# A change to a kernel

A Trainium2 kernel in Tile for eight cores. Each change is traced through the code before it is run; then its result is given, and at the end why.

## The inputs

From the reference program:

~~~python
D_MODEL = 1024
BATCH = 1
SEQ = 512
DEPTH = 1
PLE_DIM = 256
ROPE_THETA = 500000.0
EPS = 1e-6
NEG_INF = -1e30
MIX_WIDTH = D_MODEL
MLA_V_DIM = 64
MLA_NOPE_DIM = 64
MLA_ROPE_DIM = 32
MLA_QK_DIM = MLA_NOPE_DIM + MLA_ROPE_DIM
MLA_WIDTH = MIX_WIDTH // 2
MLA_HEADS = MLA_WIDTH // MLA_V_DIM
MLA_Q_RANK = 3 * D_MODEL // 8
MLA_KV_RANK = 4 * MLA_V_DIM
Q_BLOCK = 128
DIL_HEAD_DIM = 64
DIL_WIDTH = MIX_WIDTH - MLA_WIDTH
DIL_HEADS = DIL_WIDTH // DIL_HEAD_DIM
DIL_ROT_DIM = DIL_HEAD_DIM // 4
DIL_PATTERNS = ((128, 1), (512, 4), (2048, 16))
IN_SPLITS = (MLA_Q_RANK, MLA_KV_RANK, MLA_ROPE_DIM, DIL_WIDTH, DIL_WIDTH, DIL_WIDTH)
IN_WIDTH = sum(IN_SPLITS)
PEER_KEYS = 128
PEER_EXPERTS = PEER_KEYS * PEER_KEYS
PEER_HEADS = 8
PEER_QDIM = 128
PEER_HALF = PEER_QDIM // 2
PEER_TOPK = 16
PEER_CHUNK = 128
kernel_name = "hybrid_mla_dilswa_peer_encoder"
_first_inputs = setup_float32
_narrow_inputs = setup_float32
~~~

The reference program's inputs, by name, type and shape, before any split over the cores:

~~~text
x: bfloat16 [1, 512, 1024]
p: bfloat16 [1, 1, 512, 256]
g_mix: bfloat16 [1, 1024]
w_in: bfloat16 [1, 1024, 2208]
g_cq: bfloat16 [1, 384]
w_uq: bfloat16 [1, 384, 768]
g_ckv: bfloat16 [1, 256]
w_ukv: bfloat16 [1, 256, 1024]
g_out_mla: bfloat16 [1, 512]
g_out_dil: bfloat16 [1, 512]
w_out: bfloat16 [1, 1024, 1024]
g_ffn: bfloat16 [1, 1024]
w_peer_q: bfloat16 [1, 1024, 1024]
peer_keys1: bfloat16 [1, 128, 64]
peer_keys2: bfloat16 [1, 128, 64]
peer_u: bfloat16 [1, 16384, 1024]
peer_v: bfloat16 [1, 16384, 1024]
g_ple: bfloat16 [1, 1024]
w_ple_gate: bfloat16 [1, 1024, 1024]
w_ple_proj: bfloat16 [1, 256, 1024]
g_final: bfloat16 [1024]
~~~

## The kernel

This version passes the check below. Parts that the changes do not touch are left out, as marked.

~~~python
import numpy as np
import ml_dtypes
import concourse.bass as bass
from concourse import mybir
BF = mybir.dt.bfloat16
HF = mybir.dt.float16
F32 = mybir.dt.float32
I32 = mybir.dt.int32
ACT = mybir.ActivationFunctionType
ALU = mybir.AluOpType
AX = mybir.AxisListType
EPS = 1e-6
ALL = ("core_a", "core_b", "hbm")
GROUPS = [list(range(8))]
NEG = -30000.0
def input_shard_spec():
    return {
        "x": (None, ALL, None),
        "w_uq": (None, None, ALL),
        "w_ukv": (None, None, ALL),
        "w_peer_q": (None, None, ALL),
        "peer_u": (None, ALL, None),
        "peer_v": (None, ALL, None),
        "p": (None, None, ALL, None),
    }
def _mult(d):
    d = np.abs(d)
    c = (d <= 64).astype(np.float32)
    c += ((d % 4 == 0) & (d <= 256)).astype(np.float32)
    c += (d % 16 == 0).astype(np.float32)
    return c
def _rope_t(seq, rot):
    inv = 500000.0 ** (-np.arange(0, rot, 2, dtype=np.float32) / rot)
    ang = (np.arange(seq, dtype=np.float32)[:, None] * inv[None, :].astype(np.float32)).T
    c, s = np.cos(ang), np.sin(ang)
    return np.concatenate([c, c], 0), np.concatenate([-s, s], 0)
def kernel(tc, ins, outs):
# ... lines 38 to 41 left out
    def pack(parts):
        cols, offs, o = [], {}, 0
        for nm, a in parts:
            a = np.ascontiguousarray(a).view(np.uint16).reshape(128, -1)
            cols.append(a)
            offs[nm] = (o, o + a.shape[1])
            o += a.shape[1]
        return np.concatenate(cols, 1).view(bf), offs, o
# ... lines 50 to 73 left out
    NCAND = code.size
    sel = (pidx[:, None] % 16 == np.arange(16)[None, :]).astype(bf)
    cc_, offc, ncol = pack([("code", np.tile(code.astype(np.int32), (128, 1))),
# ... lines 77 to 82 left out
    with (tc.sbuf_pool(name="cst", bufs=1) as cp, tc.psum_pool(name="psum", bufs=1) as pp,
          tc.manual_schedule(engines=order)):
        nc.scalar.preload_act_table_set("natural_log_exp_and_others")
        SYNC = mybir.DependencyInfo(mybir.DependencyClass.Sync, mybir.DependencyReason.SCHED_ONLY)
        def ps(shape, dt, tag, name):
            return pp.tile(shape, dt, tag=tag, bufs={"mm": 4, "tr": 2, "u": 2}[tag], name=name)
        uT = cp.tile([128, 16, 8, 128], BF, name="uT")
        vsb = cp.tile([128, 16, 1024], BF, name="vsb")
        wq = cp.tile([128, 8, 128], BF, name="wq")
        wpl = cp.tile([128, 8, 1024], BF, name="wpl")
        cat = cp.tile([128, na], BF, name="cat")
        cct = cp.tile([128, ncol], BF, name="cct")
        gmix = cp.tile([128, 8], F32, name="gmix")
        gcol = cp.tile([128, 37], F32, name="gcol")
        hT = cp.tile([128, 8, 64], F32, name="hT")
        xnT = cp.tile([128, 8, 64], HF, name="xnT")
        pproj = cp.tile([128, 8, 64], F32, name="pproj")
        halves = cp.tile([128, 128], BF, name="halves")
        ones = cp.tile([128, 128], BF, name="ones")
        iotaM = cp.tile([128, 128, 16], BF, name="iotaM")
        iotai = cp.tile([128, 128], I32, name="iotai")
        iotar = cp.tile([128, 16, 16], BF, name="iotar")
        epst = cp.tile([128, 4], F32, name="epst")
        one = cp.tile([128, 1], F32, name="one")
        nc.vector.memset(one[:], 1.0)
        EPSC = {1024: 0, 384: 1, 256: 2, 512: 3}
        for n, c in EPSC.items():
            nc.vector.memset(epst[:, c:c + 1], n * EPS)
        def a_(nm, dt=BF):
            o0, o1 = offa[nm]
            return cat[:, o0:o1].bitcast(dt) if dt != BF else cat[:, o0:o1]
        def c_(nm, dt=BF):
            o0, o1 = offc[nm]
            return cct[:, o0:o1].bitcast(dt) if dt != BF else cct[:, o0:o1]
        def stat_r(dst, parts, n, ssp, nm):
            for i, (lh, a) in enumerate(parts):
                nc.tensor.matmul(ssp, lhsT=lh, rhs=a, start=(i == 0), stop=(i == len(parts) - 1))
            nc.scalar.activation(dst, ssp, ACT.Ln, bias=epst[:, EPSC[n]:EPSC[n] + 1])
            nc.scalar.activation(dst, dst, ACT.Exp, scale=-0.5)
        def bc(ap, k):
            return ap.unsqueeze(1).broadcast_to([128, k, ap.shape[-1]])
        def gb(cols, t):
            return cols.unsqueeze(2).broadcast_to([128, cols.shape[-1], t])
        with tc.sbuf_pool(name="front", bufs=1) as fp:
            xo = fp.tile([64, 1024], BF, name="xo")
            nc.sync.dma_start(out=xo[:], in_=x[0, :, :])
            growa = fp.tile([8, 128], BF, name="growa")
            nc.scalar.dma_start(out=growa[:], in_=ins["g_mix"][0, :].rearrange("(k p) -> k p", p=128))
            growc = fp.tile([5, 128], BF, name="growc")
            for o0, o1, nm in ((0, 3, "g_cq"), (3, 5, "g_ckv")):
                nc.scalar.dma_start(out=growc[o0:o1, :], in_=ins[nm][0, :].rearrange("(k p) -> k p", p=128))
            nc.sync.dma_start(out=cat[:], in_=ca_d[:, :])
            wc = fp.tile([128, 8, 672], BF, name="wc")
# ... lines 136 to 139 left out
            wd = fp.tile([128, 8, 192], BF, name="wd")
# ... lines 141 to 144 left out
            ropeo_t = fp.tile([96, 128], F32, name="ropeo_t")
            nc.scalar.dma_start(out=ropeo_t[64:96, :], in_=ropeo_d[bass.ds(pid, 1), :, :].rearrange("a p c -> (a p) c"))
            grow = fp.tile([32, 128], BF, name="grow")
            G_FFN, G_PLE, G_FIN, G_CQ, G_CKV, G_OUT = 0, 8, 16, 24, 27, 29
            bg = []
            def bload(o, i):
                d = nc.sync.dma_start(out=o, in_=i)
                if len(bg) >= 4:
                    tc.add_manual_dep(d.ins, bg[-4].ins.name, SYNC, reason="few loads in flight")
                bg.append(d)
            def gload(o, nm, p):
                nc.sync.dma_start(out=o, in_=(ins[nm][0, :] if nm != "g_final" else ins[nm][:]).rearrange(
                    "(k p) -> k p", p=p))
            cbt = fp.tile([128, nb], BF, name="cbt")
            dcs = fp.tile([128, 2, 512], HF, name="dcs")
            rms = fp.tile([96, 2, 512], HF, name="rms")
# ... lines 161 to 165 left out
            tbneg = fp.tile([128, nb], BF, name="tbneg")
            bload(tbneg[:], cn_d[:, :])
            wcl.append(bg[-1])
            wuq = fp.tile([128, 3, 96], BF, name="wuq")
            bload(wuq[:], ins["w_uq"][0, :, :].rearrange("(k p) c -> p k c", p=128))
            wcl.append(bg[-1])
            wur = fp.tile([128, 3, 96], BF, name="wur")
            nc.vector.memset(wur[:, :, 0:64], 0.0)
            wukv = fp.tile([128, 2, 128], BF, name="wukv")
            bload(wukv[:], ins["w_ukv"][0, :, :].rearrange("(k p) c -> p k c", p=128))
# ... lines 176 to 178 left out
            gload(grow[0:8, :], "g_ffn", 128)
            gload(grow[8:16, :], "g_ple", 128)
            gload(grow[16:24, :], "g_final", 128)
            wout = fp.tile([128, 8, 1024], BF, name="wout")
            pu, pv = ins["peer_u"], ins["peer_v"]
            def load_u(e):
                bload(vsb[:, e, :], pu[0, 128 * e:128 * e + 128, :])
            load_u(0)
            load_u(1)
            bload(cbt[:], cb_d[:, :])
            load_u(2)
            load_u(3)
            after_c = len(bg)
            for e in range(4, 11):
                load_u(e)
            for hf in range(2):
                for r4 in range(2):
                    b0 = 512 * hf + 256 * r4
                    bload(wout[64 * hf:64 * hf + 64, 4 * r4:4 * r4 + 4, :],
                          ins["w_out"][0, b0:b0 + 256, :].rearrange("(r p) f -> p r f", p=64))
            after_o = len(bg)
            for e in range(11, 16):
                load_u(e)
            kk = cp.tile([128, 128], BF, name="kk")
            bload(kk[:, 0:64], ins["peer_keys1"][0, :, :])
            bload(kk[:, 64:128], ins["peer_keys2"][0, :, :])
            bload(wq[:], ins["w_peer_q"][0, :, :].rearrange("(k p) c -> p k c", p=128))
            po = cp.tile([64, 256], BF, name="po")
            bload(po[:], ins["p"][0, 0, :, :])
            wpr = cp.tile([128, 2, 1024], BF, name="wpr")
            bload(wpr[:], ins["w_ple_proj"][0, :, :].rearrange("(k p) c -> p k c", p=128))
            bload(cct[:], cc_d[:, :])
            bg_o = len(bg)
            identh, ident = a_("identh", HF), a_("ident")
            identf = cp.tile([128, 128], F32, name="identf")
            nc.vector.memset(ones[:], 1.0)
            nc.vector.memset(halves[:], 0.0)
            nc.vector.memset(halves[0:64, 0:64], 1.0)
            nc.vector.memset(halves[64:128, 64:128], 1.0)
            dum = fp.tile([128, 512], BF, name="dum")
            nc.gpsimd.memset(dum[:], 0.0)
            def warm(n, tag="u"):
                w = ps([128, 512], F32, tag, f"warm{len(warmed)}")
                warmed.append(w)
                for _ in range(n):
                    nc.tensor.matmul(w[:], lhsT=ones[:], rhs=dum[:], start=True, stop=True)
            warmed = []
            csend = fp.tile([128, 6, 64], HF, name="csend")
            nc.vector.memset(csend[:, 5, :], 0.0)
            vd = fp.tile([128, 4, 128], HF, name="vd")
            nc.vector.memset(vd[:, :, 0:64], 1.0)
            vm = fp.tile([128, 4, 128], HF, name="vm")
            nc.vector.memset(vm[:, :, 64:128], 1.0)
            gps = ps([128, 8], BF, "u", "gpsa")
            nc.tensor.transpose(gps[:], growa[:], ident[0:8, 0:8])
            nc.vector.tensor_scalar(gmix[:], gps[:], 32.0, None, ALU.mult)
            tp = ps([128, 8, 64], BF, "tr", "tp_xo")
            for k in range(8):
                nc.tensor.transpose(tp[:, k, :], xo[:, 128 * k:128 * k + 128], ident[0:64, 0:64])
            sq = fp.tile([128, 8, 64], BF, tag="sq", bufs=2, name="sq0")
            xraw = fp.tile([128, 8, 64], BF, name="xraw")
            nc.vector.tensor_copy(xraw[:], tp[:])
            nc.vector.tensor_tensor(sq[:], xraw[:], xraw[:], ALU.mult)
            xg = fp.tile([128, 8, 64], F32, tag="xg", bufs=2, name="xg0")
            nc.vector.tensor_tensor(xg[:], xraw[:], gb(gmix[:], 64), ALU.mult)
            r0 = fp.tile([128, 64], F32, name="r0")
            ssp = ps([128, 64], F32, "u", "ss0")
            stat_r(r0[:], [(ones[:], sq[:, k, :]) for k in range(8)], 1024, ssp[:], "0")
            xoT = fp.tile([128, 8, 64], HF, name="xoT")
            X0 = cp.tile([128, 8, 8, 64], HF, name="X0", tag="XT")
            for n in range(2):
                ks = slice(4 * n, 4 * n + 4)
                xodone = nc.vector.tensor_tensor(xoT[:, ks, :], xg[:, ks, :], bc(r0[:], 4), ALU.mult)
                with tc.collective(replica_groups=GROUPS, shared_outs=[X0[:, ks, :, :]], sems=1, stream="xo"[n]) as cc:
                    inc = cc.remote_dma_broadcast_einops(
                        X0[:, ks, :, :], xoT[:, ks, :], remote_sem=cc.sems[0], repeat="R p k f -> S p k R f")
                    cc.wait_inc(cc.sems[0], inc, acquire=[X0[:, ks, :, :]])
            for d in wcl[2:]:
                tc.add_manual_dep(d.ins, xodone.ins.name, SYNC, reason="behind the broadcast of x")
            gpc = ps([128, 37], BF, "u", "gpsc")
            nc.tensor.transpose(gpc[:, 0:5], growc[:], ident[0:5, 0:5])
            warm(10)
            nc.gpsimd.iota(iotaM[:], pattern=[[1, 128], [0, 16]], base=0, channel_multiplier=0,
                           allow_small_or_imprecise_dtypes=True)
            nc.gpsimd.iota(iotai[:], pattern=[[1, 128]], base=0, channel_multiplier=0)
            nc.gpsimd.iota(iotar[:], pattern=[[1, 16], [0, 16]], base=0, channel_multiplier=0,
                           allow_small_or_imprecise_dtypes=True)
            t1 = cbt[:]
            for o0, o1, n in ((24, 27, 384), (27, 29, 256)):
                nc.vector.tensor_scalar(gcol[:, o0:o1], gpc[:, o0 - 24:o1 - 24], float(n) ** 0.5, None, ALU.mult)
            nc.vector.tensor_copy(wur[:, :, 64:80], wuq[:, :, 80:96])
            nc.vector.tensor_copy(wur[:, :, 80:96], wuq[:, :, 64:80])
            osend = fp.tile([128, 512], HF, name="osend")
            class Head:
                pass
            def head(masked, nm):
                hd = Head()
                hd.masked, hd.nm = masked, nm
                hd.PT = fp.tile([128, 4, 4, 128], HF, name="PT" + nm)
                hd.P, hd.d, hd.O = {}, {}, {}
                return hd
            def score(hd, i):
                S = ps([128, 512], F32, "mm", f"S{hd.nm}{i}")
                nc.tensor.matmul(S[:], lhsT=hd.q[:, 128 * i:128 * i + 128], rhs=hd.k[:, :], start=True,
                                 stop=not hd.masked)
                if hd.masked:
                    nc.tensor.matmul(S[:], lhsT=ident, rhs=tbneg[:, 128 * (3 - i):128 * (3 - i) + 512],
                                     start=False, stop=True)
                exps(hd, i, S)
            def exps(hd, i, S):
                m = fp.tile([128, 1], F32, tag="m", name=f"m{hd.nm}{i}", bufs=4)
                nc.vector.tensor_reduce(m[:], S[:], AX.X, ALU.max, negate=True)
                P = fp.tile([128, 512], HF, tag="P", name=f"P{hd.nm}{i}", bufs=4)
                if hd.masked:
                    nc.scalar.activation(P[:], S[:], ACT.Exp, bias=m[:])
                else:
                    d = fp.tile([128, 1], F32, tag="d", name=f"d{hd.nm}{i}", bufs=4)
                    nc.scalar.activation(P[:], S[:], ACT.Exp, bias=m[:], accum_out=d[:])
                    hd.d[i] = d
                hd.P[i] = P
            def scale(hd, i):
                d, P = hd.d[i], hd.P[i]
                nc.vector.reciprocal(d[:], d[:])
                nc.vector.tensor_scalar(P[:], P[:], d[:], None, ALU.mult)
            def turn(hd, i):
                pt = ps([128, 4, 128], HF, "tr", f"pt{hd.nm}{i}")
                for kt in range(4):
                    nc.tensor.transpose(pt[:, 3 - kt, :], hd.P[i][:, 128 * kt:128 * kt + 128], identh)
                if hd.masked:
                    nc.vector.tensor_tensor(
                        hd.PT[:, :, i, :], pt[:],
                        t1[:, 128 * i:128 * i + 512].rearrange("p (a b) -> p a b", a=4), ALU.mult)
                elif i % 2 == 0:
                    nc.scalar.copy(hd.PT[:, :, i, :], pt[:])
                else:
                    nc.vector.tensor_copy(hd.PT[:, :, i, :], pt[:])
            def gather(hd, i):
                if i % 2 == 0:
                    hd.O[i // 2] = ps([128, 2, 128], F32, "u", f"O{hd.nm}{i}")
                for kt in range(4):
                    nc.tensor.matmul(hd.O[i // 2][:, i % 2, :], lhsT=hd.v[:, kt, :], rhs=hd.PT[:, 3 - kt, i, :],
                                     start=(kt == 0), stop=(kt == 3))
            def denom(hd, osl, dsl):
                hd.rec = fp.tile([128, 2, 256], F32, name="rec" + hd.nm, tag="r" + hd.nm)
                for n in range(2):
                    nc.scalar.activation(hd.rec[osl, n, :].rearrange("p (a b) -> p a b", a=2), hd.O[n][dsl, :, :], ACT.Ln)
                nc.scalar.activation(hd.rec[osl, :, :], hd.rec[osl, :, :], ACT.Exp, scale=-1.0)
            def settle(hd, osl):
                for n in range(2):
                    nc.vector.tensor_tensor(
                        osend[osl, 256 * n:256 * n + 256].rearrange("p (a b) -> p a b", a=2), hd.O[n][osl, :, :],
                        hd.rec[osl, n, :].rearrange("p (a b) -> p a b", a=2), ALU.mult)
            def turn_u(e, act=False):
                tpu = ps([128, 8, 128], BF, "u", f"tpu{e}")
                for k in range(8):
                    nc.tensor.transpose(tpu[:, k, :], vsb[:, e, 128 * k:128 * k + 128], ident)
                if act:
                    nc.scalar.copy(uT[:, e, :, :], tpu[:])
                else:
                    nc.vector.tensor_scalar(uT[:, e, :, :].bitcast(I32), tpu[:].bitcast(I32), 0, None, ALU.bitwise_or)
            D, M = head(True, "d"), head(False, "m")
            D.v, M.v = vd, vm
            qkp = ps([128, 512], F32, "mm", "qkp")
            for k in range(8):
                nc.tensor.matmul(qkp[:], lhsT=wd[:, k, 0:128], rhs=X0[:, k, :, :].rearrange("p a b -> p (a b)"),
                                 start=(k == 0), stop=(k == 7))
            qks = fp.tile([128, 512], HF, name="qks")
            nc.scalar.copy(qks[:], qkp[:])
            vps = ps([128, 4, 64], F32, "mm", "vdps")
            def vproj(i):
                for k in range(8):
                    nc.tensor.matmul(vps[:, i, :], lhsT=X0[:, k, 2 * i:2 * i + 2, :].rearrange("p a b -> p (a b)"),
                                     rhs=wd[:, k, 128:192], start=(k == 0), stop=(k == 7))
            vproj(0)
            qkr = ps([128, 512], F32, "mm", "qkr")
            nc.tensor.matmul(qkr[:], lhsT=a_("pd", HF), rhs=qks[:], start=True, stop=True)
            ra = fp.tile([128, 512], HF, tag="ra", name="ra_d")
            rb = fp.tile([128, 512], HF, tag="rb", name="rb_d")
            nc.vector.tensor_tensor(ra[:], qks[:], dcs[:, 0, :], ALU.mult)
            nc.vector.tensor_tensor(rb[:], qkr[:], dcs[:, 1, :], ALU.mult)
            D.q = fp.tile([64, 512], HF, name="qdT")
            D.k = fp.tile([64, 512], HF, name="kdT")
            nc.vector.tensor_tensor(D.k[:], ra[64:128, :], rb[64:128, :], ALU.add)
            nc.vector.tensor_tensor(D.q[:], ra[0:64, :], rb[0:64, :], ALU.add)
            ct = ps([128, 6, 64], F32, "mm", "ct")
            for c in (5, 0, 1, 2, 3, 4):
                for k in range(8):
                    if c < 5:
                        nc.tensor.matmul(ct[:, c, :], lhsT=wc[:, k, 128 * c:128 * c + 128], rhs=xoT[:, k, :],
                                         start=(k == 0), stop=(k == 7))
                    else:
                        nc.tensor.matmul(ct[0:96, c, :], lhsT=wc[:, k, 576:672], rhs=xoT[:, k, :],
                                         start=(k == 0), stop=(k == 7))
            def mla_qk():
                qmp = ps([96, 512], F32, "mm", "qmp")
                qmr = ps([96, 512], F32, "mm", "qmr")
                for w, o in ((wuq, qmp), (wur, qmr)):
                    for k in range(3):
                        nc.tensor.matmul(o[:], lhsT=w[:, k, :], rhs=C[:, k, :, :].rearrange("p a b -> p (a b)"),
                                         start=(k == 0), stop=(k == 2))
                M.q = fp.tile([96, 512], HF, name="qmT")
                M.k = fp.tile([96, 512], HF, name="kmT")
                ram = fp.tile([128, 512], HF, name="ra_m", tag="rm")
                rbm = fp.tile([128, 512], HF, name="rb_m", tag="rmb")
                nc.vector.tensor_tensor(ram[64:96, :], qmp[64:96, :], rms[64:96, 0, :], ALU.mult)
                nc.scalar.mul(M.q[0:64, :], qmp[0:64, :], 96.0 ** -0.5)
                nc.vector.tensor_tensor(rbm[64:96, :], qmr[64:96, :], rms[64:96, 1, :], ALU.mult)
                kps = ps([64, 512], F32, "mm", "kps")
                for k in range(2):
                    nc.tensor.matmul(kps[:], lhsT=wukv[:, k, 0:64],
                                     rhs=C[:, 3 + k, :, :].rearrange("p a b -> p (a b)"), start=(k == 0), stop=(k == 1))
                nc.vector.tensor_tensor(M.q[64:96, :], ram[64:96, :], rbm[64:96, :], ALU.add)
                nc.scalar.copy(M.k[0:64, :], kps[:])
                nc.vector.tensor_copy(M.k[64:96, :].rearrange("p (a b) -> p a b", a=8), C[64:96, 5, :, :])
            def mla_v():
                vpm = ps([128, 4, 64], F32, "tr", "vmps")
                for i in range(4):
                    for k in range(2):
                        nc.tensor.matmul(vpm[:, i, :],
                                         lhsT=C[:, 3 + k, 2 * i:2 * i + 2, :].rearrange("p a b -> p (a b)"),
                                         rhs=wukv[:, k, 64:128], start=(k == 0), stop=(k == 1))
                nc.scalar.copy(vm[:, :, 0:64], vpm[:])
            sqc = fp.tile([128, 5, 64], BF, name="sqc")
            nc.scalar.activation(sqc[:], ct[:, 0:5, :], ACT.Square)
            krs = fp.tile([96, 64], HF, name="krs")
            nc.scalar.copy(krs[64:96, :], ct[64:96, 5, :])
            lo, hi = slice(0, 64), slice(64, 128)
            cg = fp.tile([128, 8, 64], F32, tag="xg", bufs=2, name="cg")
            nc.vector.tensor_tensor(cg[:, 0:5, :], ct[:, 0:5, :], gb(gcol[:, G_CQ:G_CQ + 5], 64), ALU.mult)
            vproj(1)
            rc = fp.tile([128, 2, 64], F32, name="rc")
# ... lines 410 to 412 left out
                    nc.tensor.matmul(ssc[:, i, :], lhsT=ones[:], rhs=sqc[:, k, :], start=(k == ks[0]), stop=(k == ks[-1]))
            for i, n in ((0, 384), (1, 256)):
                nc.scalar.activation(rc[:, i, :], ssc[:, i, :], ACT.Ln, bias=epst[:, EPSC[n]:EPSC[n] + 1])
            nc.scalar.activation(rc[:], rc[:], ACT.Exp, scale=-0.5)
            krp = ps([96, 64], F32, "tr", "krp")
            pmh = a_("pm", HF)
            nc.tensor.matmul(krp[:], lhsT=pmh[64:96, :], rhs=krs[64:96, :], start=True, stop=True)
            kra = fp.tile([96, 128], F32, name="kra")
            nc.vector.tensor_tensor(kra[64:96, 0:64], krs[64:96, :], ropeo_t[64:96, 0:64], ALU.mult)
            nc.vector.tensor_tensor(kra[64:96, 64:128], krp[64:96, :], ropeo_t[64:96, 64:128], ALU.mult)
            C = fp.tile([128, 6, 8, 64], HF, name="C")
            def send_c(ks, st):
                with tc.collective(replica_groups=GROUPS, shared_outs=[C[:, ks, :, :]], sems=1, stream=st) as cc:
                    inc = cc.remote_dma_broadcast_einops(
                        C[:, ks, :, :], csend[:, ks, :], remote_sem=cc.sems[0], repeat="R p k f -> S p k R f")
                    cc.wait_inc(cc.sems[0], inc, acquire=[C[:, ks, :, :]])
            nc.vector.tensor_tensor(csend[:, 0:3, :], cg[:, 0:3, :], bc(rc[:, 0, :], 3), ALU.mult)
            send_c(slice(0, 3), "c")
            nc.vector.tensor_tensor(csend[64:96, 5, :], kra[64:96, 0:64], kra[64:96, 64:128], ALU.add)
            csdone = nc.vector.tensor_tensor(csend[:, 3:5, :], cg[:, 3:5, :], bc(rc[:, 1, :], 2), ALU.mult)
            send_c(slice(3, 6), "e")
            for d in bg[after_c:after_o]:
                tc.add_manual_dep(d.ins, csdone.ins.name, SYNC, reason="behind the broadcast of c")
            score(D, 0)
            vproj(2)
            vproj(3)
            nc.scalar.copy(vd[:, :, 64:128], vps[:])
            score(D, 1)
            score(D, 2)
            turn(D, 0)
            score(D, 3)
            turn(D, 1)
            turn_u(0)
            turn(D, 2)
            turn_u(1, True)
            gather(D, 0)
            turn(D, 3)
            gather(D, 1)
            mla_qk()
            gather(D, 2)
            gather(D, 3)
            score(M, 0)
            score(M, 1)
            denom(D, hi, lo)
            score(M, 2)
            scale(M, 0)
            score(M, 3)
            mla_v()
            warm(1, "mm")
            scale(M, 1)
            turn(M, 0)
            warm(2, "mm")
            scale(M, 2)
            turn(M, 1)
            scale(M, 3)
            settle(D, hi)
            gather(M, 0)
            turn(M, 2)
            gather(M, 1)
            warm(1, "mm")
            turn(M, 3)
            gather(M, 2)
            nc.scalar.copy(osend[0:64, 0:256], M.O[0][0:64, :, :].rearrange("p a b -> p (a b)"))
            gather(M, 3)
            osdone = nc.vector.tensor_copy(osend[0:64, 256:512], M.O[1][0:64, :, :].rearrange("p a b -> p (a b)"))
            for d in bg[after_o:bg_o]:
                tc.add_manual_dep(d.ins, osdone.ins.name, SYNC, reason="behind the exchange of o")
            orecv = fp.tile([128, 8, 64], HF, name="orecv")
            with tc.collective(replica_groups=GROUPS, shared_outs=[orecv[:]], sems=1, stream="o") as cc:
                inc = cc.remote_dma_broadcast_einops(
                    orecv[:], osend[:].rearrange("p (s f) -> p s f", s=8), remote_sem=cc.sems[0],
                    rearrange="R p S f -> S p R f")
                cc.wait_inc(cc.sems[0], inc, acquire=[orecv[:]])
            gps2 = ps([128, 32], BF, "u", "gpsb")
            nc.tensor.transpose(gps2[:], grow[:], ident[0:32, 0:32])
            for o0, o1, p0, n in ((0, 24, 0, 1024), (29, 37, 24, 512)):
                nc.vector.tensor_scalar(gcol[:, o0:o1], gps2[:, p0:p0 + o1 - o0], float(n) ** 0.5, None, ALU.mult)
            nc.gpsimd.tensor_copy(identf[:], ident)
            turn_u(2)
            turn_u(3, True)
            warm(3)
            sqo = fp.tile([128, 8, 64], BF, tag="sq", bufs=2, name="sqo")
            nc.vector.tensor_tensor(sqo[:], orecv[:], orecv[:], ALU.mult)
            og = fp.tile([128, 8, 64], F32, tag="xg", bufs=2, name="og")
            nc.vector.tensor_tensor(og[:], orecv[:], gb(gcol[:, G_OUT:G_OUT + 8], 64), ALU.mult)
            ro = fp.tile([128, 64], F32, name="ro")
            sso = ps([128, 64], F32, "tr", "sso")
            stat_r(ro[:], [(halves[:], sqo[:, k, :]) for k in range(8)], 512, sso[:], "o")
            mx = fp.tile([128, 8, 64], HF, name="mx")
            for n in range(2):
                ks = slice(4 * n, 4 * n + 4)
                nc.vector.tensor_tensor(mx[:, ks, :], og[:, ks, :], bc(ro[:], 4), ALU.mult)
            turn_u(4, True)
            turn_u(5)
            turn_u(6, True)
            sqh = fp.tile([128, 8, 64], BF, tag="sq", bufs=2, name="sqh")
            hg = fp.tile([128, 8, 64], F32, tag="xg", bufs=2, name="hg")
            ssh = ps([128, 64], F32, "tr", "ssh")
            for n in range(2):
                ch = slice(4 * n, 4 * n + 4)
                hp = ps([128, 4, 64], F32, "mm", f"hp{n}")
                for c in range(4):
                    d0 = 128 * (4 * n + c)
                    for r in range(8):
                        nc.tensor.matmul(hp[:, c, :], lhsT=wout[:, r, d0:d0 + 128], rhs=mx[:, r, :],
                                         start=(r == 0), stop=(r == 7))
                nc.vector.tensor_tensor(hT[:, ch, :], hp[:], xraw[:, ch, :], ALU.add)
                nc.scalar.activation(sqh[:, ch, :], hT[:, ch, :], ACT.Square)
                nc.vector.tensor_tensor(hg[:, ch, :], hT[:, ch, :], gb(gcol[:, G_FFN + 4 * n:G_FFN + 4 * n + 4], 64),
                                        ALU.mult)
            rh = fp.tile([128, 64], F32, name="rh")
            stat_r(rh[:], [(ones[:], sqh[:, k, :]) for k in range(8)], 1024, ssh[:], "h")
            XT = cp.tile([128, 8, 8, 64], HF, name="XT", tag="XT")
            with tc.collective(replica_groups=GROUPS, shared_outs=[XT[:]], sems=2, stream="x") as cc:
                incs = []
                for n in range(2):
                    ks = slice(4 * n, 4 * n + 4)
                    nc.vector.tensor_tensor(xnT[:, ks, :], hg[:, ks, :], bc(rh[:], 4), ALU.mult)
                    incs.append(cc.remote_dma_broadcast_einops(
                        XT[:, :, ks, :], xnT[:, ks, :], remote_sem=cc.sems[n], repeat="R p k f -> S p R k f"))
                for n in range(2):
                    cc.wait_inc(cc.sems[n], incs[n], acquire=[XT[:, :, 4 * n:4 * n + 4, :]])
        with tc.sbuf_pool(name="peer", bufs=1, reuse_waits="tile") as qp:
            A = qp.tile([128, 16, 4, 8, 16], BF, name="A", tag="A")
            aps = {}
            def first(e, ks=range(8)):
                if ks[0] == 0:
                    aps[e] = ps([128, 512], F32, "mm", f"ap{e}")
                ap = aps[e]
                for k in ks:
                    nc.tensor.matmul(ap[:], lhsT=uT[:, e, k, :], rhs=XT[:, :, k, :], start=(k == 0), stop=(k == 7))
                if ks[-1] < 7:
                    return
                nc.scalar.activation(A[:, e, :, :, :].rearrange("p j r t -> p r j t"),
                                     ap[:].rearrange("p (r j t) -> p r j t", r=8, j=4), ACT.Gelu)
            Grs, oh = {}, {}
            pix = qp.tile([128, 3, 64], BF, name="pix")
            Grt = [qp.tile([128, 8, 16, 16], BF, name=f"Gr{j}") for j in range(4)]
            yrt = {j: qp.tile([128, 1024], BF, name=f"yr{j}", tag="yr", bufs=2) for j in range(2)}
            def open_buffers():
                nc.vector.memset(pix[:, 0, 0:1], 0.0)
                for j in range(4):
                    nc.vector.memset(Grt[j][:, 0, 0, 0:1], 0.0)
                for j in range(2):
                    nc.vector.memset(yrt[j][:, 0:1], 0.0)
            def onehot(j):
                o1 = qp.tile([128, 128, 16], BF, tag="o1", name=f"o1_{j}", bufs=2)
                o2 = qp.tile([128, 128, 16], BF, tag="o2", name=f"o2_{j}", bufs=2)
                def pb(s):
                    return pix[:, s, 16 * j:16 * j + 16].unsqueeze(1).broadcast_to([128, 128, 16])
                nc.vector.tensor_tensor(o2[:], iotaM[:], pb(1), ALU.is_equal)
                nc.vector.tensor_tensor(o1[:], iotaM[:], pb(0), ALU.is_equal)
                nc.vector.tensor_tensor(o1[:], o1[:], pb(2), ALU.mult)
                oh[j] = (o1, o2)
            def gates(j):
                o1, o2 = oh[j]
                Gs = qp.tile([128, 128, 16], BF, tag="Gs", name=f"Gs{j}", bufs=2)
                for t4 in range(4):
                    gp = ps([128, 4, 128], F32, ("tr", "u")[t4 % 2], f"gp{j}{t4}")
                    for t in range(4):
                        nc.tensor.matmul(gp[:, t, :], lhsT=o2[:, :, 4 * t4 + t], rhs=o1[:, :, 4 * t4 + t],
                                         start=True, stop=True)
                    nc.scalar.copy(Gs[:, :, 4 * t4:4 * t4 + 4].rearrange("p i t -> p t i"), gp[:])
                Gr = Grt[j]
# ... lines 577 to 582 left out
            def weigh(j):
                for e2 in range(2):
                    es = slice(8 * e2, 8 * e2 + 8)
                    nc.vector.tensor_tensor(A[:, es, j, :, :], A[:, es, j, :, :],
                                            Grs[j][:, :, es, :].rearrange("p r e t -> p e r t"), ALU.mult)
            yrs = {}
            ybs = {}
            def second(j, n):
                if n == 0:
                    ybs[j] = qp.tile([128, 1024], BF, tag="yb", name=f"yb{j}", bufs=2)
                yb = ybs[j]
                yp = ps([128, 512], F32, "mm", f"yp{j}{n}")
                for e in range(16):
                    nc.tensor.matmul(yp[:], lhsT=A[:, e, j, :, :].rearrange("p r t -> p (r t)"),
                                     rhs=vsb[:, e, 512 * n:512 * n + 512], start=(e == 0), stop=(e == 15))
                nc.scalar.copy(yb[:, 512 * n:512 * n + 512], yp[:])
                if n == 0:
                    return
                yr = yrt[j] if j < 2 else qp.tile([128, 1024], BF, name=f"yr{j}", tag="yr", bufs=2)
                with tc.collective(replica_groups=GROUPS, shared_outs=[yr[:]], sems=1, stream=f"y{j % 2}") as cc:
                    inc = cc.remote_dma_broadcast_einops(
                        yr[:], yb[:], remote_sem=cc.sems[0], rearrange="R (S a) f -> S (R a) f")
                    cc.wait_inc(cc.sems[0], inc, acquire=[yr[:]])
                yrs[j] = yr
            sqy = qp.tile([128, 8, 64], BF, name="sqy")
            hgy = qp.tile([128, 8, 64], BF, name="hgy")
            ry = qp.tile([128, 64], F32, name="ry")
            def collect(j):
                js = slice(16 * j, 16 * j + 16)
                yr = yrs[j]
                yt = ps([128, 8, 16], F32, "u", f"yt{j}")
                for c in range(8):
                    nc.tensor.matmul(yt[:, c, :], lhsT=yr[:, 128 * c:128 * c + 128], rhs=c_("sel"), start=True, stop=True)
                nc.vector.tensor_tensor(hT[:, :, js], yt[:], hT[:, :, js], ALU.add)
                nc.vector.tensor_tensor(sqy[:, :, js], hT[:, :, js], hT[:, :, js], ALU.mult)
                nc.vector.tensor_tensor(hgy[:, :, js], hT[:, :, js], gb(gcol[:, G_PLE:G_PLE + 8], 16), ALU.mult)
            def finish_(j):
                js = slice(16 * j, 16 * j + 16)
                ssy = ps([128, 16], F32, "u", f"ssy{j}")
                stat_r(ry[:, js], [(ones[:], sqy[:, k, js]) for k in range(8)], 1024, ssy[:], f"y{j}")
            tp = ps([128, 2, 64], BF, "tr", "tp_p")
            for k in range(2):
                nc.tensor.transpose(tp[:, k, :], po[:, 128 * k:128 * k + 128], ident[0:64, 0:64])
            pT = cp.tile([128, 2, 64], BF, name="pT")
            nc.vector.tensor_copy(pT[:], tp[:])
            for e in range(7, 13):
                turn_u(e, e % 3 == 2)
                if e == 9:
                    open_buffers()
            kblk = qp.tile([128, 256], BF, name="kblk")
            nc.vector.memset(kblk[:], 0.0)
            tpkk = ps([128, 128], BF, "u", "tpkk")
            nc.tensor.transpose(tpkk[:], kk[:], ident)
            nc.vector.tensor_copy(kblk[0:64, 0:128], tpkk[0:64, :])
            nc.vector.tensor_copy(kblk[64:128, 128:256], tpkk[64:128, :])
            qps = ps([128, 512], F32, "mm", "qps")
            for ks in (range(4), range(4, 8)):
                for k in ks:
                    q_last = nc.tensor.matmul(qps[:], lhsT=wq[:, k, :], rhs=XT[:, :, k, :], start=(k == 0), stop=(k == 7))
                if ks[0] == 0:
                    q_first = q_last
                    turn_u(13)
                    first(0, ks)
                    turn_u(14, True)
                    turn_u(15)
                    pj = ps([128, 8, 64], F32, "tr", "pj")
                    for c in range(8):
                        for k in range(2):
                            nc.tensor.matmul(pj[:, c, :], lhsT=wpr[:, k, 128 * c:128 * c + 128], rhs=pT[:, k, :],
                                             start=(k == 0), stop=(k == 1))
                    nc.scalar.preload_act_table_set("gelu_and_others")
                    nc.scalar.mul(pproj[:], pj[:], 0.5)
                    first_late = len(bg)
                    for e in range(0, 16, 2):
                        bload(vsb[:, e:e + 2, :], pv[0, 128 * e:128 * e + 256, :].rearrange("(e p) d -> p e d", p=128))
                    for q in range(4):
                        bload(wpl[:, 2 * q:2 * q + 2, :],
                              ins["w_ple_gate"][0, 256 * q:256 * q + 256, :].rearrange("(k p) c -> p k c", p=128))
                    for d in bg[first_late:]:
                        tc.add_manual_dep(d.ins, q_first.ins.name, SYNC, reason="behind the broadcast of h")
            qsb = qp.tile([128, 512], HF, name="qsb")
            nc.vector.tensor_copy(qsb[:], qps[:])
            first(0, range(4, 8))
            senc = qp.tile([128, 4, 256], F32, name="senc")
            for b2 in range(2):
                sps = ps([128, 2, 256], F32, "tr", f"sps{b2}")
                for bb in range(2):
                    b = 2 * b2 + bb
                    nc.tensor.matmul(sps[:, bb, :], lhsT=qsb[:, 128 * b:128 * b + 128], rhs=kblk[:],
                                     start=True, stop=True)
                nc.vector.scalar_tensor_tensor(
                    senc[:, 2 * b2:2 * b2 + 2, :].bitcast(I32).rearrange("p b (s k) -> p (b s) k", s=2),
# ... lines 675 to 678 left out
            vv = qp.tile([128, 4, 2, 16], F32, name="vv")
            for b in range(4):
                for s in range(2):
                    src = senc[:, b, 128 * s:128 * s + 128]
                    t2 = qp.tile([128, 128], F32, tag="t2", name=f"t2_{b}{s}", bufs=2)
# ... lines 684 to 686 left out
            idi = qp.tile([128, 2, 4, 16], I32, name="idi")
            idb = qp.tile([128, 2, 4, 16], BF, name="idb")
# ... lines 689 to 691 left out
            idr = qp.tile([128, 8, 16, 16], BF, name="idr", tag="Gs", bufs=2)
            nc.scalar.copy(idr[:].rearrange("p a r k -> p (a r) k"),
                           idb[:].rearrange("p s b r -> p (s b r)").unsqueeze(2).broadcast_to([128, 128, 16]))
            cand = qp.tile([128, 4, NCAND], F32, name="cand")
# ... lines 696 to 705 left out
            tops = qp.tile([128, 4, 16], F32, name="tops")
            for b in range(4):
                t3 = qp.tile([128, NCAND], F32, tag="t3", name=f"t3_{b}", bufs=2)
# ... lines 709 to 711 left out
            ge = qp.tile([128, 4, 16], F32, name="ge")
            nc.vector.tensor_tensor(ge[:], tops[:], tops[:, :, 0:1].broadcast_to([128, 4, 16]), ALU.subtract)
            rki = qp.tile([128, 2, 64], I32, name="rki")
            rkb = qp.tile([128, 2, 64], BF, name="rkb")
# ... lines 716 to 719 left out
            eq = qp.tile([128, 8, 16, 16], BF, name="eq", tag="Gs", bufs=2)
# ... lines 721 to 724 left out
            val = qp.tile([128, 3, 64], BF, name="val")
# ... lines 726 to 730 left out
            gs = qp.tile([128, 4], F32, name="gs")
# ... lines 732 to 742 left out
            vsend = qp.tile([16, 8, 3, 64], BF, name="vsend")
# ... lines 744 to 785 left out
            gt = qp.tile([128, 8, 64], F32, name="gt", tag="senc")
            sqf = qp.tile([128, 8, 64], BF, name="sqf")
            hgf = qp.tile([128, 8, 64], F32, name="hgf", tag="hgy2")
            gps_ = []
            for n in range(2):
                gp2 = ps([128, 4, 64], F32, "mm", f"gate{n}")
                gps_.append(gp2)
                for c in range(4):
# ... lines 794 to 811 left out
            rf = qp.tile([64, 1], F32, name="rf")
            ssf = ps([64, 1], F32, "u", "ssf")
            tpo = [ps([64, 512], F32, "mm", f"tpo{n}") for n in range(2)]
            for n in range(2):
                for c in range(4):
# ... lines 817 to 821 left out
            ofs = qp.tile([64, 2, 8, 512], BF, name="ofs", tag="A")
            for n in range(2):
                of = qp.tile([64, 512], BF, name=f"of{n}")
                if n == 0:
                    nc.vector.tensor_scalar(of[:], tpo[n][:], rf[:], None, ALU.mult)
                else:
                    nc.scalar.activation(of[:], tpo[n][:], ACT.Copy, scale=rf[:])
                ofull = ofs[:, n, :, :]
# ... lines 830 to 836 left out
~~~

## The check

Each version is built for the chip and then run in the instruction-level simulator with its race detector on. The run must end, and the outputs must be finite and agree with the reference within bounds. A version can fail by a data race, a semaphore race, a deadlock, NaN or inf, wrong values, a read of memory that it has not written, or a refusal by the build. The simulator fills memory that was never written with NaN and refuses most reads of bytes that still belong to an earlier tile. Tile gives a tile its slot at its first write; tiles of one tag take their slots in the order in which the code first writes them, while other ready work may be reordered; a deadlock over slots is found when the kernel is built. The race detector takes semaphore waits and drains, with what follows from them, as order. Queue order serves between TensorE's matmuls and transposes, except in the row-tile case below; on another engine it does not order a compute instruction's write after an earlier compute instruction's read, whatever the distance. It also counts as data races, when nothing orders them, two engines on one PSUM bank and 32-partition quadrant, reads included; two matmuls from different row tiles of one tiling mode into one bank and quadrant; and two Pool instructions in which different Q7 cores both read or both write the same 16 partitions, the cores being counted from each operand's start partition. A wait on an engine's compute instruction covers its earlier compute instructions. Most reads of SBUF or PSUM bytes last written under another tensor's name are refused, padding included.

## Change 1, to the kernel above

~~~diff
--- before.py
+++ after.py
@@ -215,7 +215,7 @@
             nc.vector.memset(halves[:], 0.0)
             nc.vector.memset(halves[0:64, 0:64], 1.0)
             nc.vector.memset(halves[64:128, 64:128], 1.0)
-            dum = fp.tile([128, 512], BF, name="dum")
+            dum = cp.tile([128, 512], BF, name="dum")
             nc.gpsimd.memset(dum[:], 0.0)
             def warm(n, tag="u"):
                 w = ps([128, 512], F32, tag, f"warm{len(warmed)}")
@@ -257,7 +257,7 @@
                 tc.add_manual_dep(d.ins, xodone.ins.name, SYNC, reason="behind the broadcast of x")
             gpc = ps([128, 37], BF, "u", "gpsc")
             nc.tensor.transpose(gpc[:, 0:5], growc[:], ident[0:5, 0:5])
-            warm(10)
+            warm(7)
             nc.gpsimd.iota(iotaM[:], pattern=[[1, 128], [0, 16]], base=0, channel_multiplier=0,
                            allow_small_or_imprecise_dtypes=True)
             nc.gpsimd.iota(iotai[:], pattern=[[1, 128]], base=0, channel_multiplier=0)
@@ -266,8 +266,6 @@
             t1 = cbt[:]
             for o0, o1, n in ((24, 27, 384), (27, 29, 256)):
                 nc.vector.tensor_scalar(gcol[:, o0:o1], gpc[:, o0 - 24:o1 - 24], float(n) ** 0.5, None, ALU.mult)
-            nc.vector.tensor_copy(wur[:, :, 64:80], wuq[:, :, 80:96])
-            nc.vector.tensor_copy(wur[:, :, 80:96], wuq[:, :, 64:80])
             osend = fp.tile([128, 512], HF, name="osend")
             class Head:
                 pass
@@ -308,13 +306,13 @@
                     nc.vector.tensor_tensor(
                         hd.PT[:, :, i, :], pt[:],
                         t1[:, 128 * i:128 * i + 512].rearrange("p (a b) -> p a b", a=4), ALU.mult)
-                elif i % 2 == 0:
+                elif i < 3:
                     nc.scalar.copy(hd.PT[:, :, i, :], pt[:])
                 else:
                     nc.vector.tensor_copy(hd.PT[:, :, i, :], pt[:])
             def gather(hd, i):
                 if i % 2 == 0:
-                    hd.O[i // 2] = ps([128, 2, 128], F32, "u", f"O{hd.nm}{i}")
+                    hd.O[i // 2] = ps([128, 2, 128], F32, "u" if hd.masked else "mm", f"O{hd.nm}{i}")
                 for kt in range(4):
                     nc.tensor.matmul(hd.O[i // 2][:, i % 2, :], lhsT=hd.v[:, kt, :], rhs=hd.PT[:, 3 - kt, i, :],
                                      start=(kt == 0), stop=(kt == 3))
@@ -360,6 +358,8 @@
             D.k = fp.tile([64, 512], HF, name="kdT")
             nc.vector.tensor_tensor(D.k[:], ra[64:128, :], rb[64:128, :], ALU.add)
             nc.vector.tensor_tensor(D.q[:], ra[0:64, :], rb[0:64, :], ALU.add)
+            nc.vector.tensor_copy(wur[:, :, 64:80], wuq[:, :, 80:96])
+            nc.vector.tensor_copy(wur[:, :, 80:96], wuq[:, :, 64:80])
             ct = ps([128, 6, 64], F32, "mm", "ct")
             for c in (5, 0, 1, 2, 3, 4):
                 for k in range(8):
@@ -449,28 +449,27 @@
             turn(D, 3)
             gather(D, 1)
             mla_qk()
+            mla_v()
             gather(D, 2)
             gather(D, 3)
+            denom(D, hi, lo)
             score(M, 0)
             score(M, 1)
-            denom(D, hi, lo)
             score(M, 2)
             scale(M, 0)
             score(M, 3)
-            mla_v()
-            warm(1, "mm")
+            warm(2, "mm")
             scale(M, 1)
             turn(M, 0)
-            warm(2, "mm")
+            warm(1, "mm")
             scale(M, 2)
             turn(M, 1)
             scale(M, 3)
             settle(D, hi)
+            turn(M, 2)
             gather(M, 0)
-            turn(M, 2)
+            turn(M, 3)
             gather(M, 1)
-            warm(1, "mm")
-            turn(M, 3)
             gather(M, 2)
             nc.scalar.copy(osend[0:64, 0:256], M.O[0][0:64, :, :].rearrange("p a b -> p (a b)"))
             gather(M, 3)
@@ -488,9 +487,8 @@
             for o0, o1, p0, n in ((0, 24, 0, 1024), (29, 37, 24, 512)):
                 nc.vector.tensor_scalar(gcol[:, o0:o1], gps2[:, p0:p0 + o1 - o0], float(n) ** 0.5, None, ALU.mult)
             nc.gpsimd.tensor_copy(identf[:], ident)
-            turn_u(2)
-            turn_u(3, True)
-            warm(3)
+            warm(2, "mm")
+            turn_u(2, True)
             sqo = fp.tile([128, 8, 64], BF, tag="sq", bufs=2, name="sqo")
             nc.vector.tensor_tensor(sqo[:], orecv[:], orecv[:], ALU.mult)
             og = fp.tile([128, 8, 64], F32, tag="xg", bufs=2, name="og")
@@ -502,9 +500,9 @@
             for n in range(2):
                 ks = slice(4 * n, 4 * n + 4)
                 nc.vector.tensor_tensor(mx[:, ks, :], og[:, ks, :], bc(ro[:], 4), ALU.mult)
+            turn_u(3)
             turn_u(4, True)
             turn_u(5)
-            turn_u(6, True)
             sqh = fp.tile([128, 8, 64], BF, tag="sq", bufs=2, name="sqh")
             hg = fp.tile([128, 8, 64], F32, tag="xg", bufs=2, name="hg")
             ssh = ps([128, 64], F32, "tr", "ssh")
@@ -625,8 +623,9 @@
                 nc.tensor.transpose(tp[:, k, :], po[:, 128 * k:128 * k + 128], ident[0:64, 0:64])
             pT = cp.tile([128, 2, 64], BF, name="pT")
             nc.vector.tensor_copy(pT[:], tp[:])
-            for e in range(7, 13):
-                turn_u(e, e % 3 == 2)
+            for e in range(6, 13):
+                turn_u(e, e % 5 in (2, 4))
+                warm(1, "mm")
                 if e == 9:
                     open_buffers()
             kblk = qp.tile([128, 256], BF, name="kblk")
~~~

### Trace

1. The hunks, in order.
   - `dum` moves from pool `fp` to `cp` (1024 B per partition).
   - `warm(10)` becomes `warm(7)`, tag "u".
   - The two `wur` copies on Vector move from before `osend` to after `D.q`.
   - `turn`: unmasked heads use Scalar for i = 0, 1, 2 and Vector for i = 3.
   - `gather`: head M's O tiles take tag "mm" (4 slots) instead of "u" (2).
   - The attention section: `mla_v()` moves up behind `mla_qk()`, `denom` moves before `score(M, 0)`, warms are re-dealt, and `turn(M, 2)` and `turn(M, 3)` each precede an earlier gather.
   - After the exchange: `warm(2, "mm")` replaces `warm(3)`, `turn_u(2, True)` stays there, and 3, 4 and 5 come after `mx`.
   - The peer section: the loop runs e = 6..12 with an added `warm(1, "mm")` and a new choice of engine.

2. `dum`. The write is `nc.gpsimd.memset(dum[:], 0.0)`; the reads are `rhs=dum[:]` in `warm`. The new warms lie inside `with tc.sbuf_pool(name="peer"...)`, after `front` has closed. Would they read reused bytes? No: `cp` encloses both pools, and `ones` is also in `cp`. All 512 columns and 128 partitions are written once.

3. Space. In the front phase, `cp` plus `fp` is unchanged. In the peer phase the resident total grows by 1024 B.
   - Printed `cp` tiles without `cat` and `cct`: 65536 for `uT` and `vsb`, 18432 for `wq` and `wpl`, 8192 for X0/XT, and about 16.6 KB of others, so about 108.8 KB, then 109.8 KB with `dum`.
   - Printed `qp` tiles: `A` 16384, `Grt` 16384, `o1`, `o2` and `Gs` 8192 each, `yr` and `yb` 4096 each, `senc` 4096, `vsend` 3072 and smaller ones, about 87 KB with NCAND near 50.
   - The sum is near 197 KB (thousands of bytes) against the roughly 208 KiB usable that the Trainium skill gives on its SBUF page (212992 B). `cat`, `cct` and the tiles in the left-out lines remain. The exact total cannot be formed; about 15 KB stands open for them.

4. `wur`. Its reader is `lhsT=w[:, k, :]` in `mla_qk`, far below the new place. Columns 0:64 are memset, and 64:80 and 80:96 are copied before that read. Can the later place close a cycle? The copies need the `wuq` load, which waits for `xodone`, an earlier Vector instruction. `bg[after_c:after_o]` wait for `csdone`, behind the copies, but `wuq` was appended before `after_c`. The Vector instructions now ahead of the copies need `qks`, `qkr` and `dcs`; none needs `wur`. No cycle.

5. `turn`. For i = 1 the change is `nc.scalar.copy(hd.PT[:, :, 1, :], pt[:])`: Scalar reads an HF PSUM tile and writes SBUF, which is legal. Head D takes the masked branch first, so it is untouched. The PT columns of different i are disjoint, and `gather(M, i)` follows `turn(M, i)` for each i: turns 0, 1, 2, then gather 0, turn 3, gathers 1, 2, 3.

6. "tr" slots (2). First writes go pt d0, d1, d2, d3, vmps, pt m0, m1, m2, m3, then `sso`. Does vmps wait on anything behind it? It needs pt d2 released, read by Vector's multiply in `turn(D, 2)`, which precedes `mla_qk`. pt m0 needs pt d3 read; pt m1 needs vmps read by `nc.scalar.copy(vm[:, :, 0:64], vpm[:])`, which comes before the M exponentials on Scalar. pt m2 needs pt m0 copied by Scalar, and pt m3 needs pt m1. Every release stands earlier in its engine's code. `mla_v` reads `C[:, 3 + k]`, which `send_c(slice(3, 6), "e")` acquires, and `wukv`, both already needed by `kps`.

7. "mm" slots (4). First writes: S d0..d3, qmp, qmr, kps, SM0..SM3, warm (2 matmuls), warm (1), OM0, OM2, then warm (2), hp0, hp1.
   - SM0 reuses Sd3's slot; SM1, SM2 and SM3 reuse qmp, qmr and kps, whose Vector and Scalar reads are inside `mla_qk`.
   - The warms follow releases of SM0 and SM1 through `tensor_reduce` and `Exp`. Warm tiles have no reader and free after their matmuls.
   - OM0 and OM2 take slots released by SM2, SM3 or a warm; those exponentials precede the copies of `turn(M, 0)` on Scalar.
   - Could OM0, kept open until its copy to `osend`, starve OM2? With four slots only two are held. No.
   - The following warm and hp0, hp1 have free slots, and the OM copies come before them in code.

8. Accumulation in the OM bank. `gather(M, 0)` closes its columns with `stop=(kt == 3)` before `gather(M, 1)` starts in the same bank. The Trainium skill says on its PSUM page that a starting matmul clears bits over the bank but not data, so the finished columns survive. Scalar's copy of `M.O[0]` comes after both halves, while `gather(M, 2)` writes another tile, hence another bank. Vector copies `M.O[1]` after `gather(M, 3)`. No shared bank.

9. "u" slots (2). tpu0, tpu1, OD0, OD2, gpsb, tpu2, tpu3 and so on. gpsb needs OD0 free; its last reader is `settle(D, hi)` on Vector, which precedes `turn(M, 3)`'s copy and `osdone`. `settle` needs `rec`, produced by `denom` on Scalar.

10. `denom` earlier. It reads `hd.O[0]` and `hd.O[1]`, so it needs gathers D 0 to 3. `gather(D, 3)` now stands directly before it on TensorE, and Scalar's preceding copies (`M.q`, `M.k`, `vm`) depend on TensorE work before that gather. The first M exponential follows `denom` on Scalar and nothing `denom` needs waits on it. Closed.

11. Coverage of `uT`. Before: 0..15. After: 0, 1, 2, 3, 4, 5 in front, 6..12 in the loop, then 13, 14, 15. Each e occurs once. The act choices are e = 7, 9, 12; both branches give the same bits. `vsb[:, 6, :]` is loaded before and overwritten by `pv` only in `bload` calls later in code, an overlap Tile orders. `if e == 9: open_buffers()` still fires once.

12. Loop warms. Trip e = 6 finds the mm slots free, since hp0 and hp1 were read by Vector into `hT`; the last trip e = 12 recycles a warm slot. `qps` and `ap0` then open in two of four slots. Names come from `len(warmed)` and stay unique. The left-out lines (410 to 412, part of gates) touch no changed name that the printed code shows.

13. Weighing. No fault was found; the space sum is the only item not fully formed, and it has a margin. The riskiest new access is `rhs=dum[:]` in the peer section, closed by `dum = cp.tile(...)`; next is OM in "mm", closed by the release order in step 7. The forecast is a pass.

Verdict before the run: it passes the check (chance of passing: 90 in 100).

### Result

The version passed the check.

## Why change 1 passed

A near version deadlocked:

~~~text
concourse.bass_interp.DeadlockException: Deadlock detected!
Tile tpu12_898 (needed by I-899, InstMatmult from kernel.py::332) is waiting for a slot of tag 'u' of pool 'psum' (bufs=2); all of that tag's slots are held by tpu10_874, tpu11_886.
If the tiles on a line above must be live at the same time, raise bufs= for their tag or give some of them another tag.
Core 0, ins I-799, BassTilePoolBoundary (release boundary of pool front) from kernel.py::126 deadlocked waiting for instruction I-909, InstMatmult from kernel.py::224 to complete in instruction I-799
[cut]
~~~

From that version to this one:

~~~diff
--- before.py
+++ after.py
@@ -216,5 +216,5 @@
             nc.vector.memset(halves[0:64, 0:64], 1.0)
             nc.vector.memset(halves[64:128, 64:128], 1.0)
-            dum = fp.tile([128, 512], BF, name="dum")
+            dum = cp.tile([128, 512], BF, name="dum")
             nc.gpsimd.memset(dum[:], 0.0)
             def warm(n, tag="u"):
~~~

The easiest place to break was the added `warm(1, "mm")` inside the peer loop: its `rhs=dum[:]` is a new, late reader of a buffer first declared in the front phase. `dum = cp.tile(...)` keeps it right, because `cp` stays open through the peer phase.

The near version differs only in `dum = fp.tile(...)`. Its message says that "release boundary of pool front" (I-799) waits for I-909, an InstMatmult from kernel.py::224. By the diff's line numbers that line is the matmul of `warm`, which reads `dum`, and a number ten above I-899 places it in the loop's last trip, e = 12. Tile tpu12 (I-899) meanwhile waits for a "u" slot, and both are held by tpu10 and tpu11.

The closing links are not named, so they are likely these. `open_buffers()`, called at `e == 9`, puts Vector memsets of peer tiles behind the release of front. The copies that would free tpu10 and tpu11 are Vector work written after them (10 % 5 = 0, 11 % 5 = 1). The late warm stands behind tpu12's transposes on TensorE, so front never closes.

The rule, from the message, is that a pool's release waits for the last use of its tiles. With `dum` in `cp`, no loop warm holds front open.

On a chip. No chip run of this version is shown, and a pass in the simulator leaves that open.

The trace in hindsight. Step 2 decided it: it named the new reads of `dum` in the peer phase and closed them with `cp`. Its question was only "Would they read reused bytes?"; the near version's failure was the release of front held back by a late reader, which steps 2 and 12 never asked. Step 11 noted `open_buffers()` at e = 9 and the engine choices, but did not join them to the "u" slots.

The recounts agree: act trips 7, 9 and 12, `uT` 0 to 15 once each, the "tr" and "mm" releases of steps 6 and 7. Step 3 rests on a guessed NCAND and on unprinted tiles, and step 4 on `wcl`, partly left out; the build and run settle the space and slot doubts.

To carry over. When a change adds a read of an earlier pool's tile inside a later pool's phase, check whether that pool's release would wait for the new reader while the reader waits, through slots and engine order, on writes behind that release.
